# Rescheduling the hand-over from the last gate projections to the output projection: statistics spreads, weight loads, pool pauses and the first split of the gated values

A Trainium2 kernel in raw Bass, reviewed for correctness before it was run.

## The reference

~~~python
import math
import jax, jax.numpy as jnp
from jax import lax
import numpy as np
D_MODEL = 1024
BATCH = 1
SEQ = 1024
DEPTH = 1
N_MIXERS = 3
CHUNK = 64
Q_BLOCK = 128
RMS_EPS = 1e-6
LN_EPS = 1e-5
CONV_WIDTH = D_MODEL
CONV_K = 31
FOX_HEAD_DIM = 64
FOX_HEADS = D_MODEL // FOX_HEAD_DIM
FOX_WIDTH = FOX_HEADS * FOX_HEAD_DIM
SSM_WIDTH = D_MODEL
SSM_GROUP = 16
SSM_GROUPS = SSM_WIDTH // SSM_GROUP
SSM_STATE = 64
DT_MIN = 1e-3
DT_MAX = 1e-1
N_CONV_LAYERS = len(range(0, DEPTH, N_MIXERS))
N_FOX_LAYERS = len(range(1, DEPTH, N_MIXERS))
N_SSM_LAYERS = len(range(2, DEPTH, N_MIXERS))
kernel_name = "interleaved_conv_fox_s5_trunk"
def rms_norm(x, g):
    xf = x.astype(jnp.float32)
    y = xf * lax.rsqrt(jnp.mean(xf * xf, axis=-1, keepdims=True) + RMS_EPS)
    return (y * g.astype(jnp.float32)).astype(x.dtype)
def head_rms(x, g):
    xf = x.astype(jnp.float32)
    return xf * lax.rsqrt(jnp.mean(xf * xf, axis=-1, keepdims=True) + RMS_EPS) * g.astype(jnp.float32)
def conv_mixer(h, w_in, conv_w, conv_b, ln_g, ln_b, w_out):
    z = h @ w_in
    a, b, gate = jnp.split(z, 3, axis=-1)
    u = a * jax.nn.sigmoid(b)
    u = lax.conv_general_dilated(
        u, conv_w[:, None, :], window_strides=(1,), padding=[(CONV_K - 1, 0)],
        dimension_numbers=("NWC", "WIO", "NWC"), feature_group_count=CONV_WIDTH,
    ) + conv_b
    uf = u.astype(jnp.float32)
    mu = jnp.mean(uf, axis=-1, keepdims=True)
    var = jnp.mean(jnp.square(uf - mu), axis=-1, keepdims=True)
    uf = (uf - mu) * lax.rsqrt(var + LN_EPS) * ln_g.astype(jnp.float32) + ln_b.astype(jnp.float32)
    u = jax.nn.silu(uf).astype(h.dtype) * jax.nn.silu(gate)
    return u @ w_out
def fox_mixer(h, w_in, f_bias, q_g, k_g, w_out):
    bsz, seq, _ = h.shape
    z = h @ w_in
    q, k, v, gate, f_logit = jnp.split(
        z, [FOX_WIDTH, 2 * FOX_WIDTH, 3 * FOX_WIDTH, 4 * FOX_WIDTH], axis=-1)
    shp = (bsz, seq, FOX_HEADS, FOX_HEAD_DIM)
    q = head_rms(q.reshape(shp), q_g)
    k = head_rms(k.reshape(shp), k_g)
    v = v.reshape(shp).astype(jnp.float32)
    log_f = jax.nn.log_sigmoid(f_logit.astype(jnp.float32) + f_bias.astype(jnp.float32))
    cum = jnp.cumsum(log_f, axis=1).transpose(0, 2, 1)
    scale = 1.0 / math.sqrt(FOX_HEAD_DIM)
    outs = []
    for blk in range(seq // Q_BLOCK):
        q0 = blk * Q_BLOCK
        q1 = q0 + Q_BLOCK
        s = jnp.einsum("bqhd,bkhd->bhqk", q[:, q0:q1], k[:, :q1]) * scale
        decay = cum[:, :, q0:q1, None] - cum[:, :, None, :q1]
        causal = jnp.arange(q0, q1)[:, None] >= jnp.arange(q1)[None, :]
        s = jnp.where(causal, s + decay, -jnp.inf)
        p = jax.nn.softmax(s, axis=-1)
        outs.append(jnp.einsum("bhqk,bkhd->bqhd", p, v[:, :q1]))
    o = jnp.concatenate(outs, axis=1).reshape(bsz, seq, FOX_WIDTH).astype(h.dtype)
    o = o * jax.nn.silu(gate)
    return o @ w_out
def _complex_affine_combine(e1, e2):
    a1r, a1i, b1r, b1i = e1
    a2r, a2i, b2r, b2i = e2
    ar = a2r * a1r - a2i * a1i
    ai = a2r * a1i + a2i * a1r
    br = a2r * b1r - a2i * b1i + b2r
    bi = a2r * b1i + a2i * b1r + b2i
    return (ar, ai, br, bi)
def ssm_mixer(h, w_in, log_dt, a_re, a_im, b_re, b_im, c_re, c_im, d_skip, w_glu, b_glu, w_out):
    bsz, seq, _ = h.shape
    f32 = jnp.float32
    z = h @ w_in
    u, gate = jnp.split(z, 2, axis=-1)
    uf = u.astype(f32)
    a_re = a_re.astype(f32)
    a_im = a_im.astype(f32)
    dt = jnp.exp(log_dt.astype(f32))[:, None]
    mag = jnp.exp(a_re * dt)
    ang = a_im * dt
    abar_re = mag * jnp.cos(ang)
    abar_im = mag * jnp.sin(ang)
    den = a_re * a_re + a_im * a_im
    nr = abar_re - 1.0
    ni = abar_im
    zr = ((nr * a_re + ni * a_im) / den)[..., None]
    zi = ((ni * a_re - nr * a_im) / den)[..., None]
    b_re = b_re.astype(f32)
    b_im = b_im.astype(f32)
    bb_re = zr * b_re - zi * b_im
    bb_im = zr * b_im + zi * b_re
    ug = uf.reshape(bsz, seq, SSM_GROUPS, SSM_GROUP)
    bu_re = jnp.einsum("bsgc,gpc->sbgp", ug, bb_re)
    bu_im = jnp.einsum("bsgc,gpc->sbgp", ug, bb_im)
    ar_t = jnp.broadcast_to(abar_re, (seq, 1, SSM_GROUPS, SSM_STATE))
    ai_t = jnp.broadcast_to(abar_im, (seq, 1, SSM_GROUPS, SSM_STATE))
    _, _, xr, xi = lax.associative_scan(
        _complex_affine_combine, (ar_t, ai_t, bu_re, bu_im), axis=0)
    y = (jnp.einsum("sbgp,gcp->bsgc", xr, c_re.astype(f32))
         - jnp.einsum("sbgp,gcp->bsgc", xi, c_im.astype(f32)))
    y = y.reshape(bsz, seq, SSM_WIDTH) + d_skip.astype(f32) * uf
    g = jax.nn.gelu(y)
    y = g * jax.nn.sigmoid(g @ w_glu.astype(f32) + b_glu.astype(f32))
    y = y.astype(h.dtype) * jax.nn.silu(gate)
    return y @ w_out
def setup_inputs(seed: int = 0) -> dict:
    key = jax.random.key(seed)
    ks = jax.random.split(key, 32)
    nrm = jax.random.normal
    D = D_MODEL
    x = nrm(ks[0], (BATCH, SEQ, D), jnp.float32)
    norm_g = 1.0 + 0.02 * nrm(ks[1], (DEPTH, D), jnp.float32)
    a_w_in = nrm(ks[2], (N_CONV_LAYERS, D, 3 * CONV_WIDTH), jnp.float32) * D ** -0.5
    a_conv_w = nrm(ks[3], (N_CONV_LAYERS, CONV_K, CONV_WIDTH), jnp.float32) * CONV_K ** -0.5
    a_conv_b = 0.02 * nrm(ks[4], (N_CONV_LAYERS, CONV_WIDTH), jnp.float32)
    a_ln_g = 1.0 + 0.02 * nrm(ks[5], (N_CONV_LAYERS, CONV_WIDTH), jnp.float32)
    a_ln_b = 0.02 * nrm(ks[6], (N_CONV_LAYERS, CONV_WIDTH), jnp.float32)
    a_w_out = nrm(ks[7], (N_CONV_LAYERS, CONV_WIDTH, D), jnp.float32) * CONV_WIDTH ** -0.5
    b_w_in = nrm(ks[8], (N_FOX_LAYERS, D, 4 * FOX_WIDTH + FOX_HEADS), jnp.float32) * D ** -0.5
    b_f_bias = jax.random.uniform(ks[9], (N_FOX_LAYERS, FOX_HEADS), jnp.float32, 1.0, 5.0)
    b_q_norm = 1.0 + 0.02 * nrm(ks[10], (N_FOX_LAYERS, FOX_HEAD_DIM), jnp.float32)
    b_k_norm = 1.0 + 0.02 * nrm(ks[11], (N_FOX_LAYERS, FOX_HEAD_DIM), jnp.float32)
    b_w_out = nrm(ks[12], (N_FOX_LAYERS, FOX_WIDTH, D), jnp.float32) * FOX_WIDTH ** -0.5
    G, P, Cg = SSM_GROUPS, SSM_STATE, SSM_GROUP
    c_w_in = nrm(ks[13], (N_SSM_LAYERS, D, 2 * SSM_WIDTH), jnp.float32) * D ** -0.5
    c_log_dt = jax.random.uniform(ks[14], (N_SSM_LAYERS, G), jnp.float32,
                                  math.log(DT_MIN), math.log(DT_MAX))
    c_a_re = -0.5 + 0.01 * nrm(ks[15], (N_SSM_LAYERS, G, P), jnp.float32)
    c_a_im = (jnp.pi * jnp.arange(P, dtype=jnp.float32))[None, None, :] \
        + 0.01 * nrm(ks[16], (N_SSM_LAYERS, G, P), jnp.float32)
    c_b_re = nrm(ks[17], (N_SSM_LAYERS, G, P, Cg), jnp.float32) * (2 * Cg) ** -0.5
    c_b_im = nrm(ks[18], (N_SSM_LAYERS, G, P, Cg), jnp.float32) * (2 * Cg) ** -0.5
    c_c_re = nrm(ks[19], (N_SSM_LAYERS, G, Cg, P), jnp.float32) * 0.5
    c_c_im = nrm(ks[20], (N_SSM_LAYERS, G, Cg, P), jnp.float32) * 0.5
    c_d = nrm(ks[21], (N_SSM_LAYERS, SSM_WIDTH), jnp.float32)
    c_w_glu = nrm(ks[22], (N_SSM_LAYERS, SSM_WIDTH, SSM_WIDTH), jnp.float32) * SSM_WIDTH ** -0.5
    c_b_glu = 0.02 * nrm(ks[23], (N_SSM_LAYERS, SSM_WIDTH), jnp.float32)
    c_w_out = nrm(ks[24], (N_SSM_LAYERS, SSM_WIDTH, D), jnp.float32) * SSM_WIDTH ** -0.5
    return {
        "x": x, "norm_g": norm_g,
        "a_w_in": a_w_in, "a_conv_w": a_conv_w, "a_conv_b": a_conv_b,
        "a_ln_g": a_ln_g, "a_ln_b": a_ln_b, "a_w_out": a_w_out,
        "b_w_in": b_w_in, "b_f_bias": b_f_bias, "b_q_norm": b_q_norm,
        "b_k_norm": b_k_norm, "b_w_out": b_w_out,
        "c_w_in": c_w_in, "c_log_dt": c_log_dt, "c_a_re": c_a_re, "c_a_im": c_a_im,
        "c_b_re": c_b_re, "c_b_im": c_b_im, "c_c_re": c_c_re, "c_c_im": c_c_im,
        "c_d": c_d, "c_w_glu": c_w_glu, "c_b_glu": c_b_glu, "c_w_out": c_w_out,
    }
def reference(x, norm_g,
              a_w_in, a_conv_w, a_conv_b, a_ln_g, a_ln_b, a_w_out,
              b_w_in, b_f_bias, b_q_norm, b_k_norm, b_w_out,
              c_w_in, c_log_dt, c_a_re, c_a_im, c_b_re, c_b_im, c_c_re, c_c_im,
              c_d, c_w_glu, c_b_glu, c_w_out):
    h = x
    for layer in range(DEPTH):
        kind = layer % N_MIXERS
        j = layer // N_MIXERS
        hn = rms_norm(h, norm_g[layer])
        if kind == 0:
            y = conv_mixer(hn, a_w_in[j], a_conv_w[j], a_conv_b[j], a_ln_g[j], a_ln_b[j], a_w_out[j])
        elif kind == 1:
            y = fox_mixer(hn, b_w_in[j], b_f_bias[j], b_q_norm[j], b_k_norm[j], b_w_out[j])
        else:
            y = ssm_mixer(hn, c_w_in[j], c_log_dt[j], c_a_re[j], c_a_im[j], c_b_re[j], c_b_im[j],
                          c_c_re[j], c_c_im[j], c_d[j], c_w_glu[j], c_b_glu[j], c_w_out[j])
        h = h + y
    return h
_drawn_inputs = setup_inputs
def setup_inputs(seed=0):
    import zlib
    import numpy as np
    out = dict(_drawn_inputs(seed))
    spreads = {}
    factors = {'norm_g': 5.148, 'a_conv_b': 4.271, 'a_ln_g': 6.773, 'a_ln_b': 7.998}
    for name, (base, spread) in spreads.items():
        noise = np.random.default_rng([zlib.crc32(name.encode()), seed]).standard_normal(out[name].shape)
        drawn = base * np.exp(spread * noise) if base else spread * noise
        out[name] = __import__('jax').numpy.asarray(drawn.astype(out[name].dtype))
    for name, factor in factors.items():
        out[name] = (out[name] * factor).astype(out[name].dtype)
    return out
~~~

## The kernel before

This version passed the check below.

Parts that the change does not touch are left out, as marked.

~~~python
from contextlib import ExitStack
import concourse.bass as bass
from concourse import mybir
F32 = mybir.dt.float32
F32R = mybir.dt.float32r
U16 = mybir.dt.uint16
ALU = mybir.AluOpType
ACT = mybir.ActivationFunctionType
P = 128
HALF = 512
RMS_EPS = 1e-6
LN_EPS = 1e-5
STAGES = [("ab", 0), ("ab", 1), ("ab", 2), ("ab", 3), ("ab", 4), ("ab", 5), ("ab", 6), ("ab", 7),
          ("g", 0), ("g", 1), ("g", 2), ("g", 3), ("g", 4), ("g", 5), ("g", 6), ("g", 7)]
POOL_TILES = (1, 4)
VECTOR_TILES = (0, 2, 3, 5, 6, 7)
CHAINS = ("odd", "before", "sum")
ROUNDS = [(chain, k) for k in range(1, 16) for chain in CHAINS if (chain, k) != ("before", 15)]
SUM_LAG = 2
LAGGED = [(chain, k - SUM_LAG * (chain == "sum")) for k in range(1, 16 + SUM_LAG) for chain in CHAINS
          if 0 < k - SUM_LAG * (chain == "sum") < 15 + (chain != "before")]
LAGGED.insert(LAGGED.index(("odd", 15)) + 2, ("y_odd", 0))
SHARED_TILE = 7
POOL_TAPS = 11
SHARED = [step for step in LAGGED if step[0] == "odd" or step[0] == "sum" and step[1] < 15]
for n in range(14 - POOL_TAPS):
    SHARED.insert(len(SHARED) - 2 + n, ("before", POOL_TAPS + 1 + n))
SHARED += [("merge", 0), ("sum", 15), ("y_odd", 0), ("less", 0), ("y_even", 0)]
CROSSED = (0, 2, 1, 3, 5, 6, 4)
CROSS_AT = {(6, 1): 0, (9, 1): 2, (11, 1): 1, (13, 0): 3, (16, 0): 5, (18, 0): 6, (19, 0): 4}
ROWS_AT = {(7, 0): 0, (10, 0): 2, (12, 0): 1, (13, 1): 3, (16, 1): 5, (18, 1): 6, (20, 0): 4}
CROSS_AFTER = {10: 0, 13: 2, 15: 1, 16: 3, 19: 5, 21: 6, 23: 4}
STATS_AT = {10: [0], 14: [1], 19: [2]}
MEAN_SPREAD_AT = {(22, 1, 2): 0, (22, 1, 6): 1}
RSTD_SPREAD_AT = {(22, 1, 4): 0, (23, 0, 0): 1}
POOL_SCALES = {0: (1, 3, 5, 7), 1: ()}
STEPS_BY = {2: (0, 0, 0), 3: (0, 0, 12), 4: (12, 12, 29), 5: (29, 35, 41),
            6: (41, 41, 59), 7: (59, 65, 71), 8: (71, 71, 87), 9: (87, 94, 100),
            10: (100, 100, 118), 11: (118, 124, 130), 12: (130, 130, 148), 13: (148, 154, 161),
            14: (161, 161, 177), 15: (177, 184, 190), 16: (190, 190, 208), 17: (208, 208, 225),
            18: (225, 225, 243), 19: (243, 243, 262), 20: (262, 262, 272), 21: (272, 272, 272),
            22: (272, 272, 272), 23: (272, 272, 272)}
FIRSTS_BY = {2: (0, 3), 3: (0, 3), 4: (3, 3), 5: (3, 3),
             6: (5, 6), 7: (6, 6), 8: (6, 6), 9: (8, 9),
             10: (9, 9), 11: (9, 9), 12: (11, 12), 13: (12, 12),
             14: (12, 12), 15: (12, 15), 16: (15, 15), 17: (15, 15),
             18: (16, 18), 19: (18, 18), 20: (18, 18), 21: (18, 18),
             22: (18, 18), 23: (18, 18)}
FIRST_AFTER = (0, 0, 0, 14, 14, 16, 35, 36, 38, 52, 53, 55, 74, 75, 77, 93, 94, 94)
PRODUCTS_BY = {2: (0, 0), 3: (0, 0), 4: (0, 7), 5: (10, 14),
               6: (16, 20), 7: (24, 27), 8: (30, 33), 9: (37, 41),
               10: (43, 47), 11: (47, 47), 12: (53, 56), 13: (60, 64),
               14: (67, 70), 15: (73, 77), 16: (79, 84), 17: (87, 91),
               18: (94, 96), 19: (100, 104), 20: (105, 105), 21: (105, 105),
               22: (105, 105), 23: (105, 105)}
W_LO_AT = {5: 0, 6: 0, 7: 4, 8: 11, 9: 17, 10: 24, 11: 30, 12: 38, 13: 44, 14: 47,
           15: 53, 16: 61, 17: 67, 18: 74, 19: 81, 20: 88, 21: 95, 22: 104, 23: 104}
BOTH_AT = ((0, 5), (0, 6), (11, 9), (24, 11), (38, 12), (47, 15), (61, 17), (74, 19))
HALF_ORDER = {0: (1, 0), 1: (1, 0), 4: (1, 0), 5: (1, 0)}
RAW_ORDER = ((0, 1), (0, 0), (1, 0))
ROW_ORDER = (4, 5, 6, 7, 0, 1, 2, 3)
ROWS_BEFORE = {1: (4,), 2: (5,), 3: (6,), 4: (7,)}
DIAGS_BEFORE = {4: (4, 5), 5: (6, 7)}
SPREAD_AT = {1: (0, 4), 0: (3, 0, 2)}
CK = 4
V_SOURCE = ((0, 0), (4, 0), (0, 0), (4, 1), (4, 1), (0, 1), (4, 0))
V_SLOT = ((0, 0), (4, 0), (0, 1), (4, 1), (0, 0), (4, 0), (0, 1))
V_SUM = {2: 0, 5: 1, 4: 2, 6: 3}
W_OPS = [("lo", 0, 0), ("lo", 0, 1), ("lo", 1, 0), ("lo", 1, 1),
         ("22-12", 2, 0), ("22-12", 2, 1), ("lo", 2, 0), ("lo", 2, 1), ("21-", 3, 0), ("21-", 3, 1),
         ("12-11", 5, 0), ("12-11", 5, 1), ("lo", 5, 0), ("lo", 5, 1), ("lo", 6, 0), ("lo", 6, 1)]
W_OP = {op: n + 1 for n, op in enumerate(W_OPS)}
W_BY_VECTOR = {("+11", 4, 0): 1, ("+11", 4, 1): 2, ("lo", 3, 0): 3, ("lo", 3, 1): 4, ("lo", 4, 0): 5, ("lo", 4, 1): 6}
W_IN_A = (1, 2, 4, 6)
W_PAUSES = {("22-12", 2, 0): CK, ("lo", 2, 0): 2 * CK, ("21-", 3, 0): 4 * CK, ("12-11", 5, 0): 5 * CK, ("lo", 5, 0): 6 * CK, ("lo", 6, 0): 7 * CK}
CONTINUES = {3: 2, 4: 0, 6: 5}
ADDS = (("11",), ("11",), ("22",), ("21",), ("21", "12", "22"), ("22",), ("12",))
POSTS = [(b, part, q) for b in (1, 0, 2, 3, 4, 5, 6) for q in range(4 + (b == 6))
         for part in (("22", "12") if (b, q) == (5, 3) else ADDS[b])]
POST = {post: n + 1 for n, post in enumerate(POSTS)}
EARLIER_ADD = {(b, part, q): max([n for b2, part2, q2 in POSTS if (part2, q2) == (part, min(q, 3))
                                  for n in [POST[b2, part2, q2]] if n < POST[b, part, q]], default=None)
               for b, part, q in POSTS}
FIRST_PIECES = 4
PIECE_BEFORE = {0: 0, 2: 1, 4: 2, 6: 3}
WARM_UPS = 11
def gated_conv_layer(nc, x, x_t, w_first, w_in, w_out, per_channel, identity, out):
    T, D = x.shape
    NT, KC = T // P, D // P
    HT = (per_channel.shape[1] // KC - 4) // 2
    PAD = HT - 1
    NH = T // HALF
    TPH = HALF // P
    UNITS = [m for kind, j in STAGES for m in ([("b", j), ("a", j)] if kind == "ab" else [("g", j)])]
    NU = len(UNITS)
    PART = {"a": 0, "b": 1, "g": 2}
    Q = HALF // 2
    STEPS = [(j, *step) for j in VECTOR_TILES
             for step in (SHARED if j == SHARED_TILE else [*LAGGED, ("less", 0), ("y_even", 0)])]
    STEP = {step: n + 1 for n, step in enumerate(STEPS)}
    STEP_END = {j: STEP[j, "y_even", 0] for j in VECTOR_TILES}
    FIRSTS = [(j, chain) for j in VECTOR_TILES for chain in CHAINS]
    FIRST = {first: n + 1 for n, first in enumerate(FIRSTS)}
    SUMS = [(j, *step) for j in POOL_TILES for step in [*ROUNDS, ("less", 0), ("y_odd", 0), ("y_even", 0)]]
    SUMS += [(SHARED_TILE, "before", k) for k in range(1, POOL_TAPS)]
    SUM = {step: n + 1 for n, step in enumerate(SUMS)}
    SUM_END = {j: SUM[j, "y_even", 0] for j in POOL_TILES}
    PRODUCTS = [(j, chain, k) for j in POOL_TILES
                for chain, k in [*((chain, 0) for chain in CHAINS), *ROUNDS]]
    PRODUCTS += [(SHARED_TILE, "before", k) for k in range(POOL_TAPS)]
    PRODUCT = {product: n + 1 for n, product in enumerate(PRODUCTS)}
    PRODUCT_END = {j: PRODUCT[j, "sum", HT - 1] for j in POOL_TILES}
    SLOTTED = [product for product in PRODUCTS if product[2] > 0 or product[0] == SHARED_TILE]
    SUM[SHARED_TILE, "before", 0] = SUM[SHARED_TILE, "before", 1]
    ctx = ExitStack()
    with ctx:
        def sb(name, shape, dt=F32, into=ctx):
            return into.enter_context(nc.sbuf_tensor(name, shape, dt))
        def sem(name):
            return ctx.enter_context(nc.semaphore(name))
        sb("gap_before_x", [P, 96])
# ... lines 122 to 156 left out
        for slot in (3, 0, 1, 2):
            if slot == 0:
                spare = sb("spare", [P, 2, KC * P])
            wb[slot] = [sb(f"wb_{part}{slot}", [P, CK, HALF], F32R) for part in ("hi", "lo")]
        raw_late = sb("raw_late", [P, KC * P])
        acc = ctx.enter_context(nc.psum_tensor("acc", [P, 4, HALF], F32))
        mm = ctx.enter_context(nc.psum_tensor("mm", [P, 4, HALF], F32))
# ... lines 164 to 194 left out
        w3lo_ready = sem("w3lo_ready")
        wlo_ready = sem("wlo_ready")
        unit_ready = {k: sem(f"{k}_ready") for k in "abg"}
        g_read = sem("g_read")
# ... lines 199 to 210 left out
        planes_by_vector = sem("planes_by_vector")
        rows_by_vector = sem("rows_by_vector")
        stats_ready = sem("stats_ready")
        mv_ready = sem("mv_ready")
# ... lines 215 to 237 left out
        PASSES = [(0, 1), (1, 1), (0, 0), (1, 0), (2, 0), (3, 0), (2, 1), (3, 1)]
        PASSES += [(m, h) for m in range(4, NU) for h in half_order(m)]
        JOBS = []
        for m, h in PASSES:
            JOBS += [("unit", m, h)]
        TURN = {job: n % 4 for n, job in enumerate(JOBS)}
        LATE = [("unit", m, h) for m, h in PASSES if m >= NU - 2]
        for n, job in enumerate(LATE):
            TURN[job] = TURN[LATE[n % 2]]
        GATED = [("gated", k, h) for h in range(NH) for k in range(KC)]
        FREE = [bank for bank in range(4) if bank not in (TURN[LATE[0]], TURN[LATE[1]])]
        for n, job in enumerate(GATED):
            TURN[job] = FREE[n % 2]
        BANK, EARLIER, LAST = TURN, {}, {}
# ... lines 252 to 254 left out
        CONV_ORDER = [*CROSSED, SHARED_TILE]
        ROWS_OF = {(j, h): NH * n + NH for n, j in enumerate(CROSSED) for h in range(NH)}
        ROWS_OF.update({(SHARED_TILE, h): NH * len(CROSSED) + h + 1 for h in range(NH)})
        DVE_SCALES = [(k, h) for h in range(NH) for k in range(KC) if k not in POOL_SCALES[h]]
        Z_COUNT = {(k, h): sum(len(POOL_SCALES[i]) for i in range(h)) + POOL_SCALES[h].index(k) + 1
                   for h in range(NH) for k in POOL_SCALES[h]}
        Z_COUNT.update({kh: n + 1 for n, kh in enumerate(DVE_SCALES)})
        LEFT = [BANK[LATE[2]], BANK[LATE[3]]]
# ... lines 263 to 388 left out
        def _(sp):
# ... lines 390 to 404 left out
                sp.wait_ge(planes_by_vector, h + 1)
                sp.wait_ge(rows_joined, NH * len(CROSSED))
                sp.dma_start_transpose(crossed()[:, NT * h:NT * (h + 1), :], planes()[:, T * h:T * (h + 1)]).then_inc(halves_in[h], 16)
            def load_first_weights(i):
                sp.dma_start(first_raw(i), w_first[i]).then_inc(w_first_in[i], 16)
            for k in range(KC):
                if k in PIECE_BEFORE:
                    load_first_weights(PIECE_BEFORE[k])
                load_columns(1, k)
            sp.dma_start(ident[:], identity).then_inc(ident_in, 16)
            for k in range(KC):
                for t in ROWS_BEFORE.get(k, ()):
                    load_rows(t)
                load_columns(0, k)
                if k == 5:
                    sp.wait_ge(w_first_lo, FIRST_PIECES // 2)
                    load_weights(2)
                    sp.dma_start(chan[:, KC:], per_channel[:, KC:]).then_inc(chan_in, 16)
            for t in range(TPH):
                load_rows(t)
                if t == 2:
                    sp.wait_ge(w_first_lo, FIRST_PIECES)
                    load_weights(3)
            for m in range(4, NU):
                if m == 5:
                    sp.wait_ge(w3lo_ready, 1)
                else:
                    sp.wait_ge(wlo_ready, max(m - 4, 1))
                load_weights(m)
                if m in CROSS_AFTER:
                    cross(CROSS_AFTER[m])
            def load_w_out(which, i, n, kp):
                sp.dma_start(w_raw(which, i).rearrange("p (k n) -> p k n", k=2),
                             w_out[n, 2 * kp + i]).then_inc(wo_in["ab".index(which)][i], 16)
            def load_x(tiles):
                for t in tiles:
                    sp.wait_ge(actv_ready, KC + t + 1)
                    sp.dma_start(nat[:, t, :], x[t * P:(t + 1) * P, :]).then_inc(x_in[t], 16)
            def store(part, t, cols=slice(0, HALF)):
                row, n = TPH * (part[0] == "2") + t, int(part[1]) - 1
                sp.dma_start(out[row * P:(row + 1) * P, n * HALF + cols.start:n * HALF + cols.stop],
                             out_part(part, t, cols)).then_inc(y_out, 16)
            sp.wait_ge(wlo_ready, NU - 4)
            load_w_out("b", 0, 0, 0)
            for h in range(NH):
                cross_half(h)
            sp.wait_ge(wlo_ready, NU - 3)
            load_w_out("a", 0, 0, 1)
            sp.wait_ge(steps_done, len(STEPS))
            sp.wait_ge(sums_done, len(SUMS))
            load_w_out("b", 1, 0, 0)
            load_w_out("a", 1, 0, 1)
            for i in range(2):
                sp.wait_ge(wb_done, W_OP["lo", 0, i])
                load_w_out("b", i, 1, 0)
            for i in range(2):
                sp.wait_ge(wb_done, W_OP["lo", 1, i])
                load_w_out("a", i, 1, 1)
            load_x(range(2))
            for i in range(2):
                sp.wait_ge(wb_done, W_OP["22-12", 2, i])
                load_w_out("b", i, 0, 0)
            sp.wait_ge(unit_ready["g"], NH * KC)
            for i in range(2):
                sp.dma_start(spare[:, i, :].rearrange("p (k n) -> p k n", k=2), w_out[0, 2 + i]).then_inc(spare_in[i], 16)
            load_x(range(2, NT))
            for i in range(2):
                sp.wait_ge(wb_late, W_BY_VECTOR["+11", 4, i])
                load_w_out("b", i, 1, 0)
            for i in range(2):
                sp.wait_ge(wb_late, W_BY_VECTOR["lo", 4, i])
                load_w_out("a", i, 0, 0)
            for q in range(TPH):
                sp.wait_ge(post_done, POST[0, "11", q])
                store("11", q)
            for i in range(2):
                sp.wait_ge(wb_done, W_OP["12-11", 5, i])
                load_w_out("a", i, 1, 1)
            for q in range(TPH):
                sp.wait_ge(post_done, POST[4, "21", q])
                store("21", q)
            for q in range(TPH):
                sp.wait_ge(post_done, POST[5, "22", q])
                store("22", q)
            for q in range(TPH + 1):
                sp.wait_ge(post_done, POST[6, "12", q])
                store("12", min(q, TPH - 1), piece_columns(6, q))
            sp.wait_ge(y_out, 16 * (NH * NT + 1))
        @block.tensor
        def _(pe):
            def spread_rms(h):
                if h == 1:
                    spread = rms_spread(1).rearrange("p (t q) -> p t q", t=TPH)
                    pe.wait_ge(ones_r_ready, 1)
                    pe.wait_ge(diag_hi_ready, TPH)
                    nc.tensor.matmul(spread, ones_r[:], diags[:, 0, :, :], start=True, stop=False)
                    pe.wait_ge(diag_lo_ready, TPH)
                    ins = nc.tensor.matmul(spread, ones_r[:], diags[:, 1, :, :], start=False, stop=True)
# ... lines 503 to 535 left out
            def project(m, h):
# ... lines 537 to 540 left out
                else:
                    pe.wait_ge(wlo_ready, m - 2)
                wait_bank(pe, ("unit", m, h))
                for k in range(KC):
                    if (m, k) == (2, KC // 2):
                        pe.wait_ge(wlo_ready, 1)
                    if (m, h) in ((2, 1), (4, 0)):
                        wait_lo(pe, h, k)
                    if (m, h, k) == SPREAD_AT[0]:
                        spread_rms(0)
                    if (m, h, k) in MEAN_SPREAD_AT:
                        spread_mean(MEAN_SPREAD_AT[m, h, k])
                    if (m, h, k) in RSTD_SPREAD_AT:
                        spread_rstd(RSTD_SPREAD_AT[m, h, k])
                    unit_terms(m, h, k)
            def spread_mean(h):
# ... lines 557 to 579 left out
            def wait_operands(b, k):
                pe.wait_ge(vlo_ready, CK * b + k + 1)
                if b in (3, 4):
                    pe.wait_ge(wb_late, W_BY_VECTOR["lo", b, k // 2])
                else:
                    pe.wait_ge(wb_done, W_OP["lo", b, k // 2])
            def read_norm(h, what):
                if what == 0:
# ... lines 588 to 620 left out
        def _(act):
# ... lines 622 to 697 left out
            def split_w_out(b, i):
# ... lines 699 to 706 left out
                if b == 3:
                    count_used(NU - 1)
                if b > 3:
                    act.wait_ge(product_ready, product_count(b - 4, TPH - 1))
# ... lines 711 to 740 left out
            def act_norm(k, h):
                act.wait_ge(z_pool if k in POOL_SCALES[h] else z_dve, Z_COUNT[k, h])
                wait_bank(act, ("gated", k, h))
                nc.scalar.activation(by_parity(bank(("gated", k, h))), y_half(k, h), ACT.Silu, scale=ln_g[:, k:k + 1],
                                     bias=ln_b[:, k:k + 1]).then_inc(actv_ready, 1)
            def split_v(b, k):
                if b in V_SUM:
                    act.wait_ge(vsum_ready, vsum_count(b, k))
# ... lines 749 to 751 left out
                if b in (2, 3):
                    count_used(NU - 1)
                if b > 3:
                    act.wait_ge(product_ready, product_count(b - 4, TPH - 1))
# ... lines 756 to 786 left out
            copy_rms(0)
            split_x(1, 5)
            sigmoid_scaled(0, 0)
            split_x(1, 6)
            split_x(1, 7)
            sigmoid_scaled(1, 0)
            split_w(4)
            act.wait_ge(chan_in, 16)
            for n in range(2):
                first_tap(n)
            for k in range(KC):
                split_x(0, k)
            read_unit(2, 1)
            act.wait_ge(taps_ready, 2)
            made, begun = 0, 2
            for m in range(2, NU):
                if 2 < m < NU - 3:
                    split_w(m + 2)
                if m == NU - 3:
                    for h in range(NH):
                        split_half(h)
                    split_w(m + 2)
                for i, h in enumerate(half_order(m)):
                    while made < PRODUCTS_BY[m][i] or begun < FIRSTS_BY[m][i]:
                        if begun < FIRSTS_BY[m][i] and (made == PRODUCTS_BY[m][i] or FIRST_AFTER[begun] <= made):
                            first_tap(begun)
                            begun += 1
                        else:
                            product(made)
                            made += 1
                    if (m, h) == (NU - 3, 1):
                        for of in range(NH):
                            join_half(of)
                        act.wait_ge(steps_done, len(STEPS))
                        act.wait_ge(sums_done, len(SUMS))
                        split_w_out(0, 0)
                    if (m, h) == (NU - 2, 1):
                        copy_rstd(0)
                        for k in range(2):
                            act_norm(k, 0)
                    if (m, h) == (NU - 1, 0):
                        for k in range(2, 4):
                            act_norm(k, 0)
                        copy_rstd(1)
                        for k in range(4, 6):
                            act_norm(k, 0)
                    if (m, h) == (NU - 1, 1):
                        for k in range(CK):
                            split_v(0, k)
                        act_norm(6, 0)
                        act_norm(7, 0)
                    if UNITS[m][0] != "a" and m > 2:
                        read_unit(m, h)
                    if m == NU - 3 and h == 1:
                        split_w_out(0, 1)
                        for i in range(2):
                            split_w_out(1, i)
                    if (m, h) in ROWS_AT:
                        join_words(ROWS_AT[m, h])
                    if (m, h) in CROSS_AT:
                        split_words(CROSS_AT[m, h])
            assert made == len(PRODUCTS) and begun == len(FIRSTS)
            for k in range(2):
                act_norm(k, 1)
            for k in range(CK):
                split_v(1, k)
            for i in range(2):
                split_w_out(2, i)
            for k in range(2, KC):
                act_norm(k, 1)
            for k in range(CK):
                split_v(2, k)
            for k in range(CK):
                split_v(3, k)
            for i in range(2):
                split_w_out(3, i)
            for i in range(2):
                split_w_out(4, i)
            for k in range(CK):
                split_v(4, k)
            for b in (5, 6):
                for k in range(CK):
                    split_v(b, k)
                for i in range(2):
                    split_w_out(b, i)
        @block.vector
        def _(dve):
            nc.vector.memset(ones[:], 1.0).then_inc(ones_ready, 1)
            dve.wait_ge(ones_ready, 1)
            nc.vector.tensor_scalar(ones_r[:], ones[:], 1.0, None, ALU.mult).then_inc(ones_r_ready, 1)
            nc.vector.memset(half_neg[:], -0.5).then_inc(exponent_ready, 1)
            nc.vector.memset(u[:, :, :, 0:PAD], 0.0).then_inc(pads_ready, 1)
            nc.vector.memset(pool_before[:, 0:1], 0.0).then_inc(pads_ready, 1)
            dve.wait_ge(pads_ready, 2)
            def rms_diagonal(t):
                dve.wait_ge(ident_in, 16)
# ... lines 883 to 975 left out
            def join_half(h):
                dve.wait_ge(halves_in[h], 16)
                dve.wait_ge(stats_ready, NT * (KC // 2 - 1))
                nc.vector.tensor_copy(half_rows(h, 1), half_crossed(h, 1)).then_inc(rows_by_vector, 1)
            def moments(h):
                dve.wait_ge(stats_ready, NT * (KC // 2 - 1) + TPH * (h + 1))
# ... lines 982 to 988 left out
            def add_11(i):
                dve.wait_ge(wo_in[1][i], 48)
                dve.wait_ge(wb_done, W_OP["lo", 2, i])
                nc.vector.tensor_tensor(w_raw("a", i), w_raw("a", i), w_raw("b", i), ALU.add).then_inc(wb_late, 1)
            def finish_wb_lo(b, i):
                dve.wait_ge(wb_hi, 2 * b + i + 1)
                hi, lo = w_pair(b, i)
                nc.vector.tensor_tensor(lo, w_source(b, i), hi.bitcast(F32), ALU.subtract).then_inc(wb_late, 1)
            def scale(k, h):
                if k in POOL_SCALES[h]:
# ... lines 999 to 1003 left out
            def gate(k, h):
# ... lines 1005 to 1007 left out
                nc.vector.tensor_tensor(sgate[:, k, half(h)], bank(("gated", k, h)), sgate[:, k, half(h)],
                                        ALU.mult).then_inc(v_ready, 1)
            def split_v(b, k):
                dve.wait_ge(vhi_ready, CK * b + k + 1)
                hi, lo = v_pair(b, k)
                nc.vector.tensor_tensor(lo, v_raw(b, k), hi.bitcast(F32), ALU.subtract).then_inc(vlo_ready, 1)
            def sum_v(b, k):
                if b == 2:
# ... lines 1016 to 1070 left out
            make_hn(0, 1)
            conv_in_raw(0, 0)
            scale_gate(1, 0)
            for k in range(2, 5):
                make_hn(0, k)
            conv_in_raw(1, 0)
            for k in range(5, KC):
                make_hn(0, k)
            dve.wait_ge(taps_ready, 2)
            done = 0
            for m in range(2, NU):
                while done < STEPS_BY[m][0]:
                    step(done)
                    done += 1
                if m > 2 and UNITS[m - 1][0] == "a":
                    conv_in(m - 1, half_order(m - 1)[1])
                while done < STEPS_BY[m][1]:
                    step(done)
                    done += 1
                if UNITS[m][0] == "a" and m > 3:
                    conv_in(m, half_order(m)[0])
                while done < STEPS_BY[m][2]:
                    step(done)
                    done += 1
                for g in STATS_AT.get(m, []):
                    take_stats(g)
            assert done == len(STEPS)
            for h in range(NH):
                split_half(h)
            for h in range(NH):
                join_half(h)
                dve.wait_ge(rows_by_vector, h + 1)
                take_stats(KC // 2 - 1, range(TPH * h, TPH * (h + 1)))
                moments(h)
            for k in range(KC):
                centre(k, 0)
            for k in range(KC):
                scale(k, 0)
            gate(0, 0)
            gate(1, 0)
            for k in range(CK):
                centre(k, 1)
            gate(2, 0)
            gate(3, 0)
            for k in range(CK):
                scale(k, 1)
            for k in range(CK, KC):
                centre(k, 1)
            for k in range(CK):
                split_v(0, k)
            for k in range(CK):
                gate(CK + k, 0)
            for k in range(CK, KC):
                scale(k, 1)
            gate(0, 1)
            gate(1, 1)
            for k in range(CK):
                split_v(1, k)
            for k in range(2, KC):
                gate(k, 1)
            posts(1, (0,))
            for k in range(CK):
                sum_v(2, k)
            posts(1, (1,))
            for k in range(CK):
                split_v(2, k)
            for i in range(2):
                add_11(i)
            for k in range(CK):
                split_v(3, k)
            posts(1, (2, 3))
            posts(0)
            posts(2, (0,))
            for i in range(2):
                finish_wb_lo(3, i)
            posts(2, (1, 2))
            for i in range(2):
                finish_wb_lo(4, i)
            for k in range(CK):
                sum_v(5, k)
            posts(2, (3,))
            for k in range(CK):
                sum_v(4, k)
            for k in range(CK):
                split_v(4, k)
            posts(3)
            posts(4, (0,))
            for k in range(CK):
                split_v(5, k)
            posts(4, (1, 2))
            for k in range(CK):
                sum_v(6, k)
            for k in range(CK):
                split_v(6, k)
            posts(4, (3,))
            for b in range(5, 7):
                posts(b)
        @block.gpsimd
        def _(pool):
            def inverse_deviation(h):
                part = slice(TPH * h, TPH * (h + 1))
                pool.wait_ge(mv_ready, TPH * (h + 1))
                nc.gpsimd.tensor_scalar(var_eps[:, part], mean_var[:, part, 1], 1.0, LN_EPS, ALU.mult,
                                        ALU.add).then_inc(veps_ready, 1)
                pool.wait_ge(veps_ready, h + 1)
                nc.gpsimd.tensor_tensor(rstd[:, part], var_eps[:, part], half_neg[:, part],
                                        ALU.pow).then_inc(rstd_ready, 1)
            def inverse_rms(tiles):
                part = slice(tiles[0], tiles[-1] + 1)
                done = rms_count(tiles[0])
                pool.wait_ge(sumsq_ready, ROW_ORDER.index(tiles[-1]) + 1)
                nc.gpsimd.tensor_scalar(mean_sq[:, part], mean_sq[:, part], 1.0 / D, RMS_EPS, ALU.mult,
                                        ALU.add).then_inc(ms_ready, 1)
                pool.wait_ge(ms_ready, done)
                nc.gpsimd.tensor_tensor(rms[:, part], mean_sq[:, part], half_neg[:, part],
                                        ALU.pow).then_inc(rms_ready, 1)
            def finish_x_lo(h, k):
                pool.wait_ge(xhi_ready, col_order(h, k) + 1)
                nc.gpsimd.tensor_tensor(x_lo[:, k, half(h)], nat[:, k, half(h)], x_hi[:, k, half(h)].bitcast(F32),
                                        ALU.subtract).then_inc(xlo_pool, 1)
            def finish_w_lo(m):
                pool.wait_ge(whi_ready, m - 1)
                if m == 2:
                    nc.gpsimd.tensor_tensor(w_lo[:, 2, 0:KC // 2, :].rearrange("p k n -> p (k n)"), raw[:, 0, 0:HALF],
                                            w_hi[:, 2, 0:KC // 2, :].rearrange("p k n -> p (k n)").bitcast(F32),
                                            ALU.subtract).then_inc(w2lo_half_ready, 1)
                ks = slice(KC // 2 if m == 2 else 0, KC)
                nc.gpsimd.tensor_tensor(w_lo[:, m % 3, ks, :].rearrange("p k n -> p (k n)"), raw[:, m % 2, ks.start * P:],
                                        w_hi[:, m % 3, ks, :].rearrange("p k n -> p (k n)").bitcast(F32),
                                        ALU.subtract).then_inc(wlo_ready, 1)
            def scale(k, h):
                pool.wait_ge(rstd_copied, h + 1)
                pool.wait_ge(y_centred, KC * h + k + 1)
                nc.gpsimd.tensor_tensor(y_half(k, h), y_half(k, h), by_parity(rstd_row(h)), ALU.mult).then_inc(z_pool, 1)
            def w_out_op(what, b, i):
                source = w_source(b, i)
                if what == "lo":
                    pool.wait_ge(wb_hi, 2 * b + i + 1)
                    hi, lo = w_pair(b, i)
                    ins = nc.gpsimd.tensor_tensor(lo, source, hi.bitcast(F32), ALU.subtract)
                elif what == "22-12":
                    pool.wait_ge(wo_in[0][i], 32)
                    pool.wait_ge(wo_in[1][i], 32)
                    ins = nc.gpsimd.tensor_tensor(source, source, w_raw("b", i), ALU.subtract)
                elif what == "21-":
                    pool.wait_ge(spare_in[i], 16)
                    pool.wait_ge(wb_late, W_BY_VECTOR["+11", 4, i])
                    ins = nc.gpsimd.tensor_tensor(source, source, w_raw("a", i), ALU.subtract)
                else:
                    pool.wait_ge(wo_in[1][i], 64)
                    pool.wait_ge(wo_in[0][i], 48)
                    ins = nc.gpsimd.tensor_tensor(source, source, w_raw("a", i), ALU.subtract)
                ins.then_inc(wb_done, 1)
            def add_lanes(j):
                pool.wait_ge(u_ready, NH * (j + 1))
                nc.gpsimd.tensor_tensor(u[:, j % 4, 2, PAD:], u[:, j % 4, 0, PAD:], u[:, j % 4, 1, PAD:],
                                        ALU.add).then_inc(both_ready, 1)
            def add_up(n):
                j, chain, k = SUMS[n]
                if chain == "less":
                    pool.wait_ge(sums_done, SUM[j, "sum", HT - 1])
                    ins = nc.gpsimd.tensor_tensor(pconv[:, 0, :], pconv[:, 0, :], pconv[:, 1, :], ALU.subtract)
                elif chain == "y_odd":
                    pool.wait_ge(sums_done, SUM[j, "less", 0])
                    ins = nc.gpsimd.tensor_tensor(y_part(j, 1), pconv[:, 1, :], pool_before[:, 1:1 + HALF], ALU.add)
                elif chain == "y_even":
                    ins = nc.gpsimd.tensor_tensor(y_part(j, 0), pconv[:, 0, :], pool_before[:, 0:HALF], ALU.subtract)
                else:
                    pool.wait_ge(prod_ready, PRODUCT[j, chain, k])
                    if k > 1:
                        pool.wait_ge(sums_done, SUM[j, chain, k - 1])
                    summand = pool_sum(chain)
                    if (j, k) == (SHARED_TILE, 1):
                        pool.wait_ge(sums_done, SUM_END[POOL_TILES[-1]])
                        summand = prod[:, SLOTTED.index((j, chain, 0)) % 4, :]
                    ins = nc.gpsimd.tensor_tensor(pool_sum(chain), summand,
                                                  prod[:, SLOTTED.index((j, chain, k)) % 4, :], ALU.add)
                ins.then_inc(sums_done, 1)
            pool.wait_ge(exponent_ready, 1)
            for t in range(TPH, NT):
                inverse_rms((t,))
            pool.wait_ge(xlo_raw, NH * KC)
            finish_w_lo(2)
            for k in range(2):
# ... lines 1255 to 1264 left out
            for n in range(len(SUMS) + 1):
                while due < NU and n >= W_LO_AT[due] or summed < KC and (n, due) >= BOTH_AT[summed]:
                    if summed < KC and (n, due) >= BOTH_AT[summed]:
                        add_lanes(summed)
# ... lines 1269 to 1274 left out
                add_up(n)
            assert (due, summed) == (NU, KC)
            for h in range(NH):
                inverse_deviation(h)
# ... lines 1279 to 1285 left out
            for op in W_OPS[4:]:
                if op in W_PAUSES:
                    pool.wait_ge(vlo_ready, W_PAUSES[op])
                w_out_op(*op)
def kernel(**inputs):
# ... lines 1291 to 1296 left out
    T, D = x.shape
    KC = D // P
# ... lines 1299 to 1317 left out
    aps = [nc.dram_tensor(k, v.shape, F32, kind="ExternalInput").ap() for k, v in arrays.items()]
    out = nc.dram_tensor("y", [T, D], F32, kind="ExternalOutput").ap()
# ... lines 1320 to 1324 left out
~~~

## The change

The change tightens the tail of the layer, where the last gate units, the layer-norm and the first output-projection operands overlap. The mean spreads and the first rstd spread enter the PE stream one or two contraction steps earlier, and both halves of the first operand split, on the scalar and vector engines, move ahead of other work. The last low-weight subtraction on the pool engine steps aside until the vector engine has joined its first half. One pool pause is dropped, and one output-weight load is queued behind a load that no longer has to wait for it.

~~~diff
--- before.py
+++ after.py
@@ -30,10 +30,10 @@
 CROSS_AT = {(6, 1): 0, (9, 1): 2, (11, 1): 1, (13, 0): 3, (16, 0): 5, (18, 0): 6, (19, 0): 4}
 ROWS_AT = {(7, 0): 0, (10, 0): 2, (12, 0): 1, (13, 1): 3, (16, 1): 5, (18, 1): 6, (20, 0): 4}
 CROSS_AFTER = {10: 0, 13: 2, 15: 1, 16: 3, 19: 5, 21: 6, 23: 4}
 STATS_AT = {10: [0], 14: [1], 19: [2]}
-MEAN_SPREAD_AT = {(22, 1, 2): 0, (22, 1, 6): 1}
-RSTD_SPREAD_AT = {(22, 1, 4): 0, (23, 0, 0): 1}
+MEAN_SPREAD_AT = {(22, 1, 0): 0, (22, 1, 4): 1}
+RSTD_SPREAD_AT = {(22, 1, 3): 0, (23, 0, 0): 1}
 POOL_SCALES = {0: (1, 3, 5, 7), 1: ()}
 STEPS_BY = {2: (0, 0, 0), 3: (0, 0, 12), 4: (12, 12, 29), 5: (29, 35, 41),
             6: (41, 41, 59), 7: (59, 65, 71), 8: (71, 71, 87), 9: (87, 94, 100),
             10: (100, 100, 118), 11: (118, 124, 130), 12: (130, 130, 148), 13: (148, 154, 161),
@@ -71,9 +71,9 @@
          ("12-11", 5, 0), ("12-11", 5, 1), ("lo", 5, 0), ("lo", 5, 1), ("lo", 6, 0), ("lo", 6, 1)]
 W_OP = {op: n + 1 for n, op in enumerate(W_OPS)}
 W_BY_VECTOR = {("+11", 4, 0): 1, ("+11", 4, 1): 2, ("lo", 3, 0): 3, ("lo", 3, 1): 4, ("lo", 4, 0): 5, ("lo", 4, 1): 6}
 W_IN_A = (1, 2, 4, 6)
-W_PAUSES = {("22-12", 2, 0): CK, ("lo", 2, 0): 2 * CK, ("21-", 3, 0): 4 * CK, ("12-11", 5, 0): 5 * CK, ("lo", 5, 0): 6 * CK, ("lo", 6, 0): 7 * CK}
+W_PAUSES = {("22-12", 2, 0): CK, ("lo", 2, 0): 2 * CK, ("21-", 3, 0): 4 * CK, ("12-11", 5, 0): 5 * CK, ("lo", 6, 0): 7 * CK}
 CONTINUES = {3: 2, 4: 0, 6: 5}
 ADDS = (("11",), ("11",), ("22",), ("21",), ("21", "12", "22"), ("22",), ("12",))
 POSTS = [(b, part, q) for b in (1, 0, 2, 3, 4, 5, 6) for q in range(4 + (b == 6))
          for part in (("22", "12") if (b, q) == (5, 3) else ADDS[b])]
@@ -447,13 +447,13 @@
             sp.wait_ge(wlo_ready, NU - 4)
             load_w_out("b", 0, 0, 0)
             for h in range(NH):
                 cross_half(h)
-            sp.wait_ge(wlo_ready, NU - 3)
-            load_w_out("a", 0, 0, 1)
             sp.wait_ge(steps_done, len(STEPS))
             sp.wait_ge(sums_done, len(SUMS))
             load_w_out("b", 1, 0, 0)
+            sp.wait_ge(wlo_ready, NU - 3)
+            load_w_out("a", 0, 0, 1)
             load_w_out("a", 1, 0, 1)
             for i in range(2):
                 sp.wait_ge(wb_done, W_OP["lo", 0, i])
                 load_w_out("b", i, 1, 0)
@@ -829,11 +829,11 @@
                             act_norm(k, 0)
                         copy_rstd(1)
                         for k in range(4, 6):
                             act_norm(k, 0)
-                    if (m, h) == (NU - 1, 1):
                         for k in range(CK):
                             split_v(0, k)
+                    if (m, h) == (NU - 1, 1):
                         act_norm(6, 0)
                         act_norm(7, 0)
                     if UNITS[m][0] != "a" and m > 2:
                         read_unit(m, h)
@@ -1113,12 +1113,12 @@
             gate(2, 0)
             gate(3, 0)
             for k in range(CK):
                 scale(k, 1)
+            for k in range(CK):
+                split_v(0, k)
             for k in range(CK, KC):
                 centre(k, 1)
-            for k in range(CK):
-                split_v(0, k)
             for k in range(CK):
                 gate(CK + k, 0)
             for k in range(CK, KC):
                 scale(k, 1)
@@ -1189,8 +1189,10 @@
                 nc.gpsimd.tensor_tensor(x_lo[:, k, half(h)], nat[:, k, half(h)], x_hi[:, k, half(h)].bitcast(F32),
                                         ALU.subtract).then_inc(xlo_pool, 1)
             def finish_w_lo(m):
                 pool.wait_ge(whi_ready, m - 1)
+                if m == NU - 1:
+                    pool.wait_ge(rows_by_vector, 1)
                 if m == 2:
                     nc.gpsimd.tensor_tensor(w_lo[:, 2, 0:KC // 2, :].rearrange("p k n -> p (k n)"), raw[:, 0, 0:HALF],
                                             w_hi[:, 2, 0:KC // 2, :].rearrange("p k n -> p (k n)").bitcast(F32),
                                             ALU.subtract).then_inc(w2lo_half_ready, 1)
~~~

## The check

The check is the build for the chip, then a run in the instruction-level simulator with its race detector on. The run must end, and the outputs must be finite and agree with the reference within bounds. The ways it can end:

A. it passes
B. a data race: two accesses to the same memory (SBUF, PSUM or DRAM) that nothing orders, a PSUM bank conflict among them
C. a semaphore race: a wait that different increments can meet, or an increment or clear that is not ordered with a wait and can change what the wait sees
D. deadlock or hang: instructions wait on each other for ever, whether the build finds the cycle, the simulator stops, or the run times out
E. NaN or inf turns up in an output or on the way
F. wrong values: finite, but they differ from the reference by more than the check allows
G. a read of memory that was never written or still holds another tile's data, or an access out of bounds
H. the build refuses the kernel: no space, an operand or instruction that the hardware rules do not allow, or a check of the builder such as low-precision accumulation
I. the chip stops the program with an error

## The review, before the run

**Pool's new wait.** `finish_w_lo(NU - 1)` now waits for `rows_by_vector` to reach 1.
- That increment comes from DVE's `join_half(0)`. It needs `halves_in[0]`, which SP issues in `cross_half(0)`, and `stats_ready` at 24.
- SP reaches `cross_half` after `wlo_ready >= NU - 4 = 20`, which `finish_w_lo(22)` gives. It also needs `rows_joined >= 14`, whose last join is at (20, 0), and DVE's planes.
- `len(SUMS)` is 2·47 + 10 = 104, and units 22 and 23 are both due at 104, so every sum is issued first.
- Nothing on this path needs `wlo_ready` 21, so there is no cycle.

**SP order.** `load_w_out("a", 0, 0, 1)` still follows `wlo_ready >= NU - 3`. Each buffer has its own `wo_in` semaphore, so the counts 32, 48 and 64 keep their meaning. Act's `split_w_out(1, 0)` only waits longer.

**Spreads.** The order stays mean 0, rstd 0, mean 1, rstd 1. Mean and rstd come from DVE and Pool work that does not depend on units 22 or 23 completing. An earlier place can stall PE but not lock it.

**Dropped pause.** `("lo", 5, i)` still waits for `wb_hi >= 11 + i`. Act reaches that only after `product_ready` for block 1, so the reused weight pair is free.

**Progress of the moved splits.**
- Act's `split_v(0, k)` needs gates 0 to 3 of half 0.
- Those need `act_norm(0..3, 0)`, which Act has already issued.
- DVE reaches its own `split_v(0, k)` after `scale(0..3, 1)`, which needs `copy_rstd(1)`. Act does that earlier too.
- `vhi_ready` and `vlo_ready` keep their order, so there is no deadlock.

**Storage written by the moved split (least trusted).**
- `V_SLOT[0]` is (0, 0): a first block and a time half. The four slots, hi and lo, take 4·4·2 KiB·2 = 64 KiB per partition. That equals `x_hi` plus `x_lo`, two [P, 8, 1024] four-byte tensors.
- Beside `nat`, `sgate`, `u` and the weights there is no room for another 64 KiB. `v_pair` itself is not shown, but the slots appear to reuse the projection input. The guard `if b in (2, 3): count_used(NU - 1)` for the half-1 slots fits this.
- Block 0 therefore overwrites blocks 0 to 3 of half 0 of `x_hi` (Act) and `x_lo` (DVE).
- PE reads these bytes in every half-0 unit, the last being `project(23, 0)`.

Before the change, the split ran under `(m, h) == (NU - 1, 1)`. Act had then already executed `read_unit(23, 0)`, which needs that unit's finished bank. That program order protected the slot, and the shown code has no explicit PE wait for block 0.

Now the split runs in the `(NU - 1, 0)` branch, ahead of `read_unit(m, h)` for (23, 0). The other waits Act has passed do not cover it:
- `read_unit(22, 1)` proves only that unit 22 is complete.
- `copy_rstd(1)` proves that `spread_rstd(1)` ran. `RSTD_SPREAD_AT` places it at (23, 0, 0), before `unit_terms(23, 0, 0)`.
- `act_norm(4, 0)` and `act_norm(5, 0)` prove scales and gates on DVE and Pool.
- The gates depend on units 16 to 19 of `sgate`, not on unit 23.

No chain runs from the matmuls of `project(23, 0)` to Act's write of the hi part, or to DVE's write of the lo part, which waits only on `vhi_ready`.

**Timing.** PE reads blocks 0 to 3 first, while Act still has the read of unit (22, 1), four norms and a copy to do. The values may therefore come out right. A detector that asks for ordering should still report the pair.

**Numerics and shapes.** Operations, shapes and dtypes are unchanged. Nothing new is read before it is written.

Chances: A 0.15, B 0.76, C 0.02, D 0.03, E 0.01, F 0.02, G 0.01, H 0.00, I 0.00.

Forecast: B

## The result

The version failed with a data race.

~~~text
RaceCondition: Single-core race (core 0)
WRITE(x_hi) without proper synchronization with prior op READ(x_hi) which is PE instruction #1140, but this WRITE is only synchronized with PE instructions through #1137.
Prior Instruction I-1593 :  PE Matmult out=[dt.float32@mm_set:[[2048, 128], [1, 512]]] in=[dt.float32r@x_hi_set:[[8192, 128], [1, 512]], dt.float32r@w_lo_set+2048:[[3072, 128], [1, 128]]] start_tensor_calc=False stop_tensor_calc=False tile_size=(128, 128) tile_position=(0, 0) 
Current Instruction I-2702 : ACT Activation wait:S[v_ready]>=1 out=[dt.float32r@x_hi_set:[[8192, 128], [1, 512]]] in=[dt.float32@sgate_set:[[8192, 128], [1, 512]], 0, 1, 0] func=ActivationFunctionType.Copy  update:S[vhi_ready]++1
~~~

## The repair

A later version passed the same check. Against the failing version:

~~~diff
--- before.py
+++ after.py
@@ -824,21 +824,21 @@
                         copy_rstd(0)
                         for k in range(2):
                             act_norm(k, 0)
                     if (m, h) == (NU - 1, 0):
                         for k in range(2, 4):
                             act_norm(k, 0)
                         copy_rstd(1)
                         for k in range(4, 6):
                             act_norm(k, 0)
+                    if (m, h) == (NU - 1, 1):
                         for k in range(CK):
                             split_v(0, k)
-                    if (m, h) == (NU - 1, 1):
                         act_norm(6, 0)
                         act_norm(7, 0)
                     if UNITS[m][0] != "a" and m > 2:
                         read_unit(m, h)
                     if m == NU - 3 and h == 1:
                         split_w_out(0, 1)
                         for i in range(2):
                             split_w_out(1, i)
                     if (m, h) in ROWS_AT:
~~~

## Why

**The lines at fault.** In Act's loop the change moved `for k in range(CK): split_v(0, k)` out of the branch `if (m, h) == (NU - 1, 1):` into the branch for `(NU - 1, 0)`. With `NU` = 24 the split of block 0 now runs on the trip (23, 0). That is above `read_unit(m, h)` for the same trip; before, it came one trip after that read.

**What is overwritten.** The write in the message is `split_v(0, 0)`. It copies `sgate` into `x_hi`, waits on `S[v_ready]>=1` and increments `vhi_ready`. Its output starts at the beginning of `x_hi` and is 512 wide, so it covers contraction step 0, half 0. The storage is projection input that PE still uses.

**Which matmul still reads it.** The prior read multiplies that block of `x_hi` by `w_lo_set+2048` and writes the start of `mm_set`.
- A row of `w_lo` has 3072 elements: three slots of 1024. Offset 2048 is slot 2, so `m % 3` is 2 and the step is `k` = 0.
- The start of `mm` is bank 0. With eight passes listed first, (22, 0) is job 44 if the half order there is (0, 1), so it takes bank 0. (23, 0) is `LATE[2]` and shares that bank.
- Units 2, 8, 14 and 20 also use slot 2 and bank 0 for half 0, but all come earlier on PE, and Act has already executed `read_unit(20, 0)`.

That leaves `project(23, 0)` at `k` = 0.

**What Act knew about PE.** In `project`, the test `(m, h, k) in RSTD_SPREAD_AT` comes before `unit_terms(m, h, k)`, and the table holds `(23, 0, 0): 1`. Act's `copy_rstd(1)` therefore shows that the spread is complete, and nothing later.

The message says Act is synchronized through #1137 and the read is #1140. This fits three matmuls per contraction step after the spread, with #1140 the last of them. The body of `unit_terms` is not printed, so that count is an inference. The norms before the split add ordering with DVE and Pool, and `v_ready` adds DVE's gates. None of these waits for the terms of unit 23.

**The repair.** It moves one line: `if (m, h) == (NU - 1, 1):` again stands above the `split_v(0, k)` loop. Act then executes `read_unit(23, 0)` first, and that read needs the finished bank. PE's reads of half 0 for the last unit are complete before Act writes `x_hi`.

DVE's `split_v(0, k)` keeps its new early place, but it waits on `vhi_ready`, which Act now raises later. Its write is ordered by the same chain.

This cures the fault: the writer again follows the completion of the last reader, and no check was relaxed.

**What has nothing to do with it.** The repair leaves all other changes in place, and the repaired version passes. They are the mean and rstd spread positions, the dropped `("lo", 5, 0)` pause, SP's load order, Pool's `rows_by_vector` wait and the DVE order. `RSTD_SPREAD_AT` keeps its (23, 0, 0) entry in both versions.

**Not settled.** The message names one pair. Whether the tool would also have reported blocks 1 to 3, or DVE's write of the lo parts, is not run. Whether any value came out wrong is not shown.

## On a chip

The missing order is real on a chip: the Trainium skill's architecture overview says the engines run in parallel and meet only through semaphores, so a late PE could multiply by gated values instead of the input and give wrong gates for unit 23. In ordinary timing the harm may not show, because by the code PE reaches the `k` = 0 terms directly after the spread, while Act still has `copy_rstd(1)` and two norms to do. No run on a chip is shown.

## The review in hindsight

The review was right, and for the right reason. The deciding step was to ask what had protected the slot before the move: "That program order protected the slot, and the shown code has no explicit PE wait for block 0."

It then went through the later waits that Act had already passed. It found that `copy_rstd(1)` proves only the spread placed "at (23, 0, 0), before `unit_terms(23, 0, 0)`". The tool's #1137 against #1140 matches that boundary.

The identity of the storage was inferred from sizes and from the `count_used(NU - 1)` guard on the half-1 slots, because `v_pair` is not printed. The message confirmed it for the hi part by naming `x_hi` as the output. The separate remark that the values may still come out right was kept apart from the question of ordering, which is what the detector asks about.

## What to carry to other kernels

When an instruction is moved earlier in one engine's program, list the waits it used to stand behind; a read of a finished accumulator may have been the only proof that another engine had released a buffer. For each buffer used again, find its earlier readers, on every engine and in DMA, and follow a chain of semaphores from each one's completion to the new write. A wait on work issued just before the last reader, such as a spread at the head of the same contraction loop, covers nothing after itself.
